# A change to a kernel

A Trainium2 kernel in Tile for eight cores. Each change is traced through the code before it is run; then its result is given, and at the end why.

## The reference

~~~python
import jax, jax.numpy as jnp
from jax import lax
import numpy as np
D_MODEL = 1024
BATCH = 1
SEQ = 512
DEPTH = 2
ATT_HEAD_DIM = 64
ATT_DIM = D_MODEL // 2
ATT_HEADS = ATT_DIM // ATT_HEAD_DIM
Q_BLOCK = 128
CONV_DIM = D_MODEL // 2
CONV_WIDTH = 3
POOL_WINDOWS = (2, 4, 8, 16)
N_POOL_GROUPS = len(POOL_WINDOWS)
POOL_DIM = D_MODEL // 2
POOL_GROUP_DIM = POOL_DIM // N_POOL_GROUPS
N_BRANCHES = 3
BRANCH_DIM = D_MODEL // 2
IN_COLS = 3 * ATT_DIM + 3 * CONV_DIM + POOL_DIM + N_BRANCHES * D_MODEL
PEER_HEADS = 8
N_KEYS = 128
N_EXPERTS = N_KEYS * N_KEYS
PEER_QUERY_DIM = 256
PEER_HALF_DIM = PEER_QUERY_DIM // 2
PEER_TOPK = 16
PEER_TOKEN_CHUNK = 128
PLE_DIM = 256
RMS_EPS = 1e-6
kernel_name = "hybrid_stickbreak_conv_pool_peer"
def rmsnorm(x, g):
    xf = x.astype(jnp.float32)
    y = xf * lax.rsqrt(jnp.mean(xf * xf, axis=-1, keepdims=True) + RMS_EPS)
    return (y * g.astype(jnp.float32)).astype(x.dtype)
def stick_breaking_attention(q, k, v):
    b, h, s, dh = q.shape
    nb = s // Q_BLOCK
    scale = dh ** -0.5
    q_blocks = q.reshape(b, h, nb, Q_BLOCK, dh).transpose(2, 0, 1, 3, 4)
    k_pos = jnp.arange(s)
    def block(args):
        blk, q_blk = args
        q_pos = blk * Q_BLOCK + jnp.arange(Q_BLOCK)
        mask = k_pos[None, :] < q_pos[:, None]
        z = jnp.einsum('bhqd,bhkd->bhqk', q_blk, k).astype(jnp.float32) * scale
        log_beta = jax.nn.log_sigmoid(z)
        log_stay = jnp.where(mask, jax.nn.log_sigmoid(-z), 0.0)
        log_remain = lax.cumsum(log_stay, axis=3, reverse=True) - log_stay
        w = jnp.where(mask, jnp.exp(log_beta + log_remain), 0.0)
        return jnp.einsum('bhqk,bhkd->bhqd', w.astype(v.dtype), v)
    out = lax.map(block, (jnp.arange(nb), q_blocks))
    return out.transpose(1, 2, 0, 3, 4).reshape(b, h, s, dh)
def causal_short_conv(u, w):
    s = u.shape[1]
    up = jnp.pad(u, ((0, 0), (CONV_WIDTH - 1, 0), (0, 0)))
    return sum(w[j] * up[:, j:j + s] for j in range(CONV_WIDTH))
def causal_pool_mixer(u, pool_w):
    s = u.shape[1]
    pos = jnp.arange(s)
    outs = []
    for gi, win in enumerate(POOL_WINDOWS):
        ug = u[..., gi * POOL_GROUP_DIM:(gi + 1) * POOL_GROUP_DIM].astype(jnp.float32)
        cs = jnp.cumsum(ug, axis=1)
        shifted = jnp.pad(cs, ((0, 0), (win, 0), (0, 0)))[:, :s]
        count = jnp.minimum(pos + 1, win).astype(jnp.float32)
        pooled = (cs - shifted) / count[None, :, None] - ug
        outs.append(jnp.einsum('bsc,cd->bsd', pooled.astype(u.dtype), pool_w[gi]))
    return jnp.concatenate(outs, axis=-1)
def peer_ffn(xn, w_query, sub_keys, expert_u, expert_v):
    b, s, d = xn.shape
    q = jnp.einsum('bsd,dn->bsn', xn, w_query).reshape(b, s, PEER_HEADS, 2, PEER_HALF_DIM)
    scores = jnp.einsum('bshpc,hpkc->bshpk', q, sub_keys).astype(jnp.float32)
    half_vals, half_idx = lax.top_k(scores, PEER_TOPK)
    cand_vals = (half_vals[..., 0, :, None] + half_vals[..., 1, None, :]).reshape(
        b, s, PEER_HEADS, PEER_TOPK * PEER_TOPK)
    cand_idx = (half_idx[..., 0, :, None] * N_KEYS + half_idx[..., 1, None, :]).reshape(
        b, s, PEER_HEADS, PEER_TOPK * PEER_TOPK)
    top_vals, top_pos = lax.top_k(cand_vals, PEER_TOPK)
    expert_idx = jnp.take_along_axis(cand_idx, top_pos, axis=-1)
    gates = jax.nn.softmax(top_vals, axis=-1)
    n_chunks = (b * s) // PEER_TOKEN_CHUNK
    n_sel = PEER_HEADS * PEER_TOPK
    xc = xn.reshape(n_chunks, PEER_TOKEN_CHUNK, d)
    ic = expert_idx.reshape(n_chunks, PEER_TOKEN_CHUNK, n_sel)
    gc = gates.reshape(n_chunks, PEER_TOKEN_CHUNK, n_sel).astype(xn.dtype)
    def chunk(args):
        x_t, i_t, g_t = args
        u = jnp.take(expert_u, i_t, axis=0)
        act = jax.nn.gelu(jnp.einsum('ted,td->te', u, x_t)) * g_t
        return jnp.einsum('te,ted->td', act, jnp.take(expert_v, i_t, axis=0))
    return lax.map(chunk, (xc, ic, gc)).reshape(b, s, d)
def setup_float32(seed: int = 0) -> dict:
    key = jax.random.key(0)
    ks = jax.random.split(key, 20)
    def nrm(k, shape, scale):
        return jax.random.normal(k, shape, jnp.float32) * scale
    return {
        "x": nrm(ks[0], (BATCH, SEQ, D_MODEL), 1.0),
        "p": nrm(ks[1], (DEPTH, BATCH, SEQ, PLE_DIM), 1.0),
        "norm_mix": 1.0 + nrm(ks[2], (DEPTH, D_MODEL), 0.02),
        "w_in": nrm(ks[3], (DEPTH, D_MODEL, IN_COLS), D_MODEL ** -0.5),
        "q_norm": 1.0 + nrm(ks[4], (DEPTH, ATT_HEAD_DIM), 0.02),
        "k_norm": 1.0 + nrm(ks[5], (DEPTH, ATT_HEAD_DIM), 0.02),
        "conv_w": nrm(ks[6], (DEPTH, CONV_WIDTH, CONV_DIM), CONV_WIDTH ** -0.5),
        "pool_w": nrm(ks[7], (DEPTH, N_POOL_GROUPS, POOL_GROUP_DIM, POOL_GROUP_DIM), POOL_GROUP_DIM ** -0.5),
        "pool_scale": 1.0 + nrm(ks[8], (DEPTH, POOL_DIM), 0.02),
        "w_branch": nrm(ks[9], (DEPTH, N_BRANCHES, BRANCH_DIM, D_MODEL), BRANCH_DIM ** -0.5),
        "w_out": nrm(ks[10], (DEPTH, D_MODEL, D_MODEL), D_MODEL ** -0.5),
        "norm_ffn": 1.0 + nrm(ks[11], (DEPTH, D_MODEL), 0.02),
        "w_query": nrm(ks[12], (DEPTH, D_MODEL, PEER_HEADS * PEER_QUERY_DIM), D_MODEL ** -0.5),
        "sub_keys": nrm(ks[13], (DEPTH, PEER_HEADS, 2, N_KEYS, PEER_HALF_DIM), PEER_HALF_DIM ** -0.5),
        "expert_u": nrm(ks[14], (DEPTH, N_EXPERTS, D_MODEL), D_MODEL ** -0.5),
        "expert_v": nrm(ks[15], (DEPTH, N_EXPERTS, D_MODEL), PEER_HEADS ** -0.5),
        "norm_ple": 1.0 + nrm(ks[16], (DEPTH, D_MODEL), 0.02),
        "w_ple_gate": nrm(ks[17], (DEPTH, D_MODEL, D_MODEL), D_MODEL ** -0.5),
        "w_ple_proj": nrm(ks[18], (DEPTH, PLE_DIM, D_MODEL), PLE_DIM ** -0.5),
    }
def reference_float32(x, p, norm_mix, w_in, q_norm, k_norm, conv_w, pool_w, pool_scale, w_branch,
              w_out, norm_ffn, w_query, sub_keys, expert_u, expert_v, norm_ple,
              w_ple_gate, w_ple_proj):
    b, s, _ = x.shape
    splits = np.cumsum([ATT_DIM, ATT_DIM, ATT_DIM, CONV_DIM, CONV_DIM, CONV_DIM, POOL_DIM])
    h = x
    for i in range(DEPTH):
        xn = rmsnorm(h, norm_mix[i])
        proj = jnp.einsum('bsd,dn->bsn', xn, w_in[i])
        q, k, v, cb, cc, cu, pu, gate_logits = jnp.split(proj, splits, axis=-1)
        def heads(t):
            return t.reshape(b, s, ATT_HEADS, ATT_HEAD_DIM).transpose(0, 2, 1, 3)
        qh = rmsnorm(heads(q), q_norm[i])
        kh = rmsnorm(heads(k), k_norm[i])
        att = stick_breaking_attention(qh, kh, heads(v))
        att = att.transpose(0, 2, 1, 3).reshape(b, s, ATT_DIM)
        conv = cb * causal_short_conv(cc * cu, conv_w[i])
        pool = causal_pool_mixer(pu, pool_w[i]) * pool_scale[i]
        branches = jnp.stack([att, conv, pool], axis=2)
        branch_d = jnp.einsum('bsjc,jcd->bsjd', branches, w_branch[i])
        gates = jax.nn.sigmoid(gate_logits.reshape(b, s, N_BRANCHES, D_MODEL))
        mixed = jnp.sum(gates * branch_d, axis=2)
        h = h + jnp.einsum('bsd,de->bse', mixed, w_out[i])
        h = h + peer_ffn(rmsnorm(h, norm_ffn[i]), w_query[i], sub_keys[i], expert_u[i], expert_v[i])
        ple_gate = jax.nn.sigmoid(jnp.einsum('bsd,de->bse', rmsnorm(h, norm_ple[i]), w_ple_gate[i]))
        h = h + ple_gate * jnp.einsum('bsr,rd->bsd', p[i], w_ple_proj[i])
    return h
_drawn_inputs = setup_float32
def setup_float32(seed=0):
    import zlib
    import numpy as np
    out = dict(_drawn_inputs(seed))
    spreads = {}
    factors = {'q_norm': 4.365, 'k_norm': 4.07, 'pool_scale': 2.696, 'norm_ple': 32.829}
    for name, (base, spread) in spreads.items():
        noise = np.random.default_rng([zlib.crc32(name.encode()), seed]).standard_normal(out[name].shape)
        drawn = base * np.exp(spread * noise) if base else spread * noise
        out[name] = __import__('jax').numpy.asarray(drawn.astype(out[name].dtype))
    for name, factor in factors.items():
        out[name] = (out[name] * factor).astype(out[name].dtype)
    return out
def setup_inputs():
    return {k: jnp.asarray(v).astype(jnp.bfloat16) for k, v in setup_float32(0).items()}
def reference(**inputs):
    out = reference_float32(**{k: v.astype(jnp.float32) for k, v in inputs.items()})
    return jax.tree.map(lambda v: v.astype(jnp.bfloat16), out)
~~~

## The kernel

This version passes the check below. Parts that the changes do not touch are left out, as marked.

~~~python
import numpy as np
import ml_dtypes
import concourse.bass as bass
import concourse.tile as tile
from concourse import mybir
F32 = mybir.dt.float32
BF = mybir.dt.bfloat16
F16 = mybir.dt.float16
I32 = mybir.dt.int32
ACT = mybir.ActivationFunctionType
ALU = mybir.AluOpType
GROUP = [list(range(8))]
CORES = ("core_a", "core_b", "hbm")
EPS = 1e-6
KEY_SCALE = 8000.0
KEY_TOP = 129500.0
KEY_FLOOR = 1500.0
def input_shard_spec():
    return {
        "conv_w": (None, None, CORES),
        "pool_w": (None, ("core_a", "core_b"), None, "hbm"),
        "pool_scale": (None, CORES),
        "expert_u": (None, CORES, None),
        "expert_v": (None, CORES, None),
        "w_branch": (None, None, None, CORES),
        "sub_keys": (None, CORES, None, None, None),
        "w_query": (None, None, CORES),
    }
# ... lines 29 to 52 left out
def kernel(tc: tile.TileContext, ins: dict, outs: list) -> None:
    nc = tc.nc
    V, A, G, PE, SP = nc.vector, nc.scalar, nc.gpsimd, nc.tensor, nc.sync
# ... lines 56 to 62 left out
    with tc.sbuf_pool(name="w", bufs=1) as W, tc.psum_pool(name="ps", bufs=1) as P:
        def psum(shape, u, dt=F32):
            return P.tile(shape, dt, name=f"c{u}", tag=f"c{u}", bufs=2)
        def psum_big(shape, dt=F32):
            return P.tile(shape, dt, name="hv", tag="hv", bufs=2)
        def psum_fill(shape, dt=F32):
            return P.tile(shape, dt, name="fl", tag="fl", bufs=2)
        def tmp(shape, dt, name, bufs=1):
            return W.tile(shape, dt, name=name, tag=name, bufs=bufs)
        x4 = []
        for t in range(4):
            x = W.tile([128, 1024], BF, name=f"x{t}", tag=f"ut{12 + t}")
            SP.dma_start(out=x[:], in_=ins["x"][0, t * 128 : t * 128 + 128, :])
            x4.append(x)
        cbf = W.tile([128, 256], BF, name="cbf")
        A.dma_start(out=cbf[:], in_=d_bf[:, :])
        identb, mean = cbf[:, 0:128], cbf[:, 128:256]
        cf = W.tile([128, f16c.shape[1]], F16, name="cf")
        A.dma_start(out=cf[:], in_=d_f16[:, :])
        sm = W.tile([58, 128], BF, name="sm")
        G.memset(sm[:], 0.0)
        for i, k in enumerate(("norm_mix", "norm_ffn", "norm_ple")):
            G.dma_start(out=sm[i * 16 : i * 16 + 16, :], in_=ins[k][:, :].rearrange("l (m p) -> (l m) p", p=128))
        G.dma_start(out=sm[48:50, 0:64], in_=ins["q_norm"][:, :])
        G.dma_start(out=sm[48:50, 64:128], in_=ins["k_norm"][:, :])
        G.dma_start(out=sm[50:56, 0:64], in_=ins["conv_w"][:, :, :].rearrange("l j c -> (l j) c"))
        G.dma_start(out=sm[56:58, 0:64], in_=ins["pool_scale"][:, :])
        C = {k: cf[:, a : a + n] for k, (a, n) in off.items()}
        iota = C["iota"].rearrange("p (i t) -> p i t", t=8)
        epst = W.tile([128, 3], F32, name="epst")
        V.memset(epst[:, 0:1], EPS)
        V.memset(epst[:, 1:2], -0.5 * KEY_TOP / KEY_SCALE)
        V.memset(epst[:, 2:3], 1.0)
        smp = psum_fill([128, 58], BF)
        PE.transpose(smp[:], sm[:], identb[0:58, 0:58])
        smt = W.tile([128, 58], F32, name="smt")
        V.tensor_copy(smt[:], smp[:])
        V.tensor_scalar(smt[0:64, 48:50], smt[0:64, 48:50], 0.125, None, ALU.mult)
        def newton(x, n):
            a = tmp([128, n], F32, f"na{n}", 2)
            r = tmp([128, n], F32, f"nr{n}", 2)
            V.tensor_scalar(r[:].bitcast(I32), x[:].bitcast(I32), -0.5, float(0x5F3759DF), ALU.mult, ALU.add)
            for _ in range(2):
                V.scalar_tensor_tensor(a[:], x[:], -0.5, r[:], ALU.mult, ALU.mult)
                V.tensor_tensor(a[:], a[:], r[:], ALU.mult)
                V.scalar_tensor_tensor(r[:], a[:], 1.5, r[:], ALU.add, ALU.mult)
            return r
        def first_norm(u):
            ss = tmp([128, 2], F32, "ss", 2)
            for t in range(2):
                sq = W.tile([128, 1024], BF, name="xsq", tag=f"ut{8 + u * 2 + t}")
                xt = x4[u * 2 + t]
                if t:
                    V.scalar_tensor_tensor(sq[:], xt[:], 1.0, xt[:], ALU.mult, ALU.mult, accum_out=ss[:, t : t + 1])
                else:
                    A.activation(sq[:], xt[:], ACT.Square, accum_out=ss[:, t : t + 1])
            x = tmp([128, 2], F32, "rx2", 2)
            V.tensor_scalar(x[:], ss[:], 1.0 / 1024.0, EPS, ALU.mult, ALU.add)
            r = newton(x, 2)
            X = W.tile([128, 8, 8, 32], F16, name=f"X{u}", tag=f"X{u}")
            for t in range(2):
                xn = W.tile([128, 1024], F16, name="xnat", tag=f"ut{4 + u * 2 + t}")
                V.tensor_scalar(xn[:], x4[u * 2 + t][:], r[:, t : t + 1], None, ALU.mult)
                pt = psum_big([128, 8, 128], F16)
                for m in range(8):
                    PE.transpose(pt[:, m, :], xn[:, m * 128 : m * 128 + 128], C["ident"])
                V.tensor_tensor(
                    X[:, t * 4 : t * 4 + 4, :, :].rearrange("p r m j -> p m r j"),
                    pt[:].rearrange("p m (r j) -> p m r j", r=4),
                    smt[:, 0:8].unsqueeze(2).unsqueeze(3).to_broadcast([128, 8, 4, 32]),
                    ALU.mult,
                )
            return X
        def load_own():
            w["xs"] = []
            for u in range(2):
                xs = W.tile([32, 1024], BF, name=f"xs{u}", tag="ex", bufs=2)
                SP.dma_start(out=xs[:], in_=ins["x"][0, bass.ds(pid * 32 + u * 256, 32), :])
                w["xs"].append(xs)
        def own_tokens():
            h = []
            for u in range(2):
                xs = w["xs"][u]
                pst = psum_big([128, 8, 32], BF)
                for m in range(8):
                    PE.transpose(pst[:, m, :], xs[:, m * 128 : m * 128 + 128], identb[0:32, 0:32])
                t = W.tile([128, 8, 32], F32, name=f"h{u}")
                V.tensor_copy(t[:], pst[:])
                h.append(t)
            return h
        def rms(which, l, u):
            o = which * 16 + l * 8
            sq = tmp([128, 8, 32], BF, "sq", 2)
            A.activation(sq[:], h[u][:], ACT.Square)
            hg = tmp([128, 8, 32], F32, "hg", 2)
            G.tensor_tensor(hg[:], h[u][:], smt[:, o : o + 8].unsqueeze(2).to_broadcast([128, 8, 32]), ALU.mult)
            ms = psum([128, 32], u)
            for m in range(8):
                PE.matmul(ms[:], lhsT=mean, rhs=sq[:, m, :], start=(m == 0), stop=(m == 7))
            x = tmp([128, 32], F32, "rx", 2)
            V.tensor_scalar(x[:], ms[:], EPS, None, ALU.add)
            r = newton(x, 32)
            xn = tmp([128, 8, 32], F16, "xn", 2)
            V.tensor_tensor(xn[:], hg[:], r[:].unsqueeze(1).to_broadcast([128, 8, 32]), ALU.mult)
            return xn
        def exchange(dst, src, u, **pattern):
            with tc.collective(
                replica_groups=GROUP, shared_outs=[dst[0]], sems=1, stream=f"u{u}"
            ) as cc:
                n = cc.remote_dma_broadcast_einops(dst[1], src, remote_sem=cc.sems[0], **pattern)
                cc.wait_inc(cc.sems[0], n or 16, acquire=[dst[0]])
        def allgather(xn, u):
            X = W.tile([128, 8, 8, 32], F16, name=f"X{u}", tag=f"X{u}")
            exchange((X[:], X[:]), xn[:], u, repeat="R p m t -> S p R m t")
            return X
        def v3(ap):
            return ap.rearrange("p (r j) -> p r j", r=8)
        def pace(first, behind):
            tc.add_manual_dep(
                first.ins, behind.ins.name, mybir.DependencyInfo(mybir.DependencyClass.Sync, mybir.DependencyReason.DATA),
                reason="pace",
            )
        def load_in(l, behind=None):
            w = {}
            w["win"] = win = W.tile([128, 8, 7, 128], BF, name="win", tag="win")
            wv = ins["w_in"][l, :, :].rearrange("(m p) n -> p m n", p=128)
            for i in (0, 1, 2, 3, 4, 5):
                t, o = ((0, 0), (0, 64), (1, 0), (1, 64), (2, 0), (2, 64))[i]
                d = SP.dma_start(out=win[:, :, t, o : o + 64], in_=wv[:, :, bass.ds(pid * 64 + i * 512, 64)])
                if behind:
                    pace(d, behind)
            SP.dma_start(out=win[:, :, 3, :], in_=wv[:, :, bass.ds((pid >> 1) * 128 + 3072, 128)])
            for b in range(3):
                SP.dma_start(out=win[:, :, 4 + b, :], in_=wv[:, :, bass.ds(pid * 128 + 3584 + b * 1024, 128)])
            w["pw"] = pw = W.tile([128, 64], BF, name="pw", tag="pw")
            SP.dma_start(out=pw[:], in_=ins["pool_w"][l, 0, :, :])
            return w
        def load_branch(l, w, rs):
            if "wb" not in w:
                w["wb"] = W.tile([128, 3, 4, 128], BF, name="wb", tag="wb")
            for r in rs:
                for b in range(3):
                    SP.dma_start(
                        out=w["wb"][r * 16 : r * 16 + 16, b, :, :],
                        in_=ins["w_branch"][l, b, r * 64 : r * 64 + 64, :].rearrange("(k p) d -> p k d", p=16),
                    )
        def load_query(l, w):
            w["wq"] = wq = W.tile([128, 8, 256], BF, name="wq", tag="wq")
            SP.dma_start(out=wq[:], in_=ins["w_query"][l, :, :].rearrange("(k p) n -> p k n", p=128))
            w["skn"] = skn = W.tile([128, 2, 128], BF, name="skn", tag="skn")
            SP.dma_start(out=skn[:], in_=ins["sub_keys"][l, 0, :, :, :].rearrange("t k c -> k t c"))
        def load_embed(l, w):
            for u in range(2):
                w[f"pn{u}"] = pn = W.tile([32, 256], BF, name=f"pn{u}", tag=f"pn{u}")
                SP.dma_start(out=pn[:], in_=ins["p"][l, 0, bass.ds(pid * 32 + u * 256, 32), :])
            w["wpp"] = wpp = W.tile([128, 2, 1024], BF, name="wpp", tag="wpp")
            SP.dma_start(out=wpp[:], in_=ins["w_ple_proj"][l, :, :].rearrange("(k p) n -> p k n", p=128))
        def load_wo(l, w):
            w["wo"] = wo = W.tile([128, 8, 1024], BF, name="wo", tag="wo")
            for k in range(0, 8, 4):
                SP.dma_start(
                    out=wo[:, k : k + 4, :],
                    in_=ins["w_out"][l, k * 128 : k * 128 + 512, :].rearrange("(k p) n -> p k n", p=128),
                )
        def mixer(l, u, w, st):
            win = w["win"]
            X = allgather(rms(0, l, u), u) if l else first_norm(u)
            yield
            def proj(ps, t):
                for m in range(8):
                    st["mm"] = PE.matmul(v3(ps), lhsT=win[:, m, t, :], rhs=X[:, :, m, :], start=(m == 0), stop=(m == 7))
            pqk = psum([128, 2, 256], u)
            proj(pqk[:, 0, :], 0)
            st["gate"] = st["mm"]
            sqk = tmp([128, 256], F16, "sqk")
            act = A.activation(sqk[:], pqk[:, 0, :], ACT.Square)
            with tc.issue_after(act.ins):
                act = A.preload_act_table_set("natural_log_exp_and_others")
            PE.matmul(pqk[:, 1, :], lhsT=C["blk"], rhs=sqk[:], start=True, stop=True)
            rk = tmp([128, 256], F32, "rk")
            with tc.issue_after(act.ins):
                A.activation(rk[:], pqk[:, 1, :], ACT.Ln, bias=epst[:, 0:1])
            A.activation(rk[:], rk[:], ACT.Exp, scale=-0.5)
            qT = tmp([64, 256], F16, "qT")
            kT = tmp([64, 256], F16, f"kT{u}")
            V.scalar_tensor_tensor(qT[:], pqk[0:64, 0, :], smt[0:64, 48 + l : 49 + l], rk[0:64, :], ALU.mult, ALU.mult)
            V.scalar_tensor_tensor(
                kT[:], pqk[64:128, 0, :], smt[64:128, 48 + l : 49 + l], rk[64:128, :], ALU.mult, ALU.mult
            )
            pvc = psum([128, 256], u)
            proj(pvc[:], 1)
            vT = tmp([64, 256], F16, "vT")
            A.copy(vT[:], pvc[0:64, :])
            cb = tmp([64, 256], F32, "cb")
            A.copy(cb[:], pvc[64:128, :])
            pv = psum([128, 2, 64], u, F16)
            for t in range(2):
# ... lines 260 to 262 left out
            st[f"kT{u}"], st[f"vn{u}"] = kT, vn
            BRs = tmp([64, 3, 256], F16, "BRs", 2)
            mask2 = C["mask"].unsqueeze(1).to_broadcast([128, 2, 128])
            def diag(ap):
                return ap[:, 0:384].rearrange("p (b q) -> p b q", b=3)[:, 0:3:2, :]
            banks = []
            for kind in ("tri", "low")[: u + 1]:
# ... lines 270 to 277 left out
                e = W.tile([128, 512], F32, name="e", tag="tm", bufs=3)
                A.activation(e[:, 0:n], z[:, 0:n], ACT.Abs)
                A.activation(e[:, 0:n], e[:, 0:n], ACT.Exp, scale=-1.0)
                A.activation(e[:, 0:n], e[:, 0:n], ACT.Ln, bias=epst[:, 2:3])
                sf = tmp([128, 512], F32, "sf", 2)
                V.scalar_tensor_tensor(sf[:, 0:n], z[:, 0:n], 0.0, e[:, 0:n], ALU.max, ALU.add)
                s16 = tmp([128, 512], F16, "s16", 2)
                if kind == "tri":
                    V.tensor_tensor(diag(s16), diag(sf), mask2, ALU.mult)
                    A.copy(s16[:, 128:256], sf[:, 128:256])
                else:
                    V.tensor_copy(s16[:], sf[:])
                banks.append((kind, n, z, sf, s16))
            po = psum([128, 256], u)
            first = True
            for kind, n, z, sf, s16 in banks:
                def acc(o, lhsT, rhs, stop=False):
                    PE.matmul(o, lhsT=lhsT, rhs=rhs, start=False, stop=stop, skip_group_check=True)
# ... lines 296 to 304 left out
                ag = W.tile([128, 512], F32, name="ag", tag="tm", bufs=3)
                V.tensor_tensor(ag[:, 0:n], z[:, 0:n], sf[:, 0:n], ALU.subtract)
                wt = tmp([128, 512], F16, "wt", 2)
                A.activation(wt[:, 0:n], ag[:, 0:n], ACT.Exp)
                vk = st[f"vn{u if kind == 'tri' else 0}"]
                if kind == "tri":
                    V.tensor_tensor(diag(wt), diag(wt), mask2, ALU.mult)
                last = kind == "low" or u == 0
                PE.matmul(po[0:64, :], lhsT=vk[:, 0, :], rhs=wt[:, 0:256], start=first, stop=False, skip_group_check=True)
                if kind == "tri":
                    PE.matmul(
                        po[0:64, 128:256], lhsT=vk[:, 1, :], rhs=wt[:, 256:384], start=False, stop=last, skip_group_check=True
                    )
                else:
                    PE.matmul(
                        po[0:64, :], lhsT=vk[:, 1, :], rhs=wt[:, 256:512], start=False, stop=last, skip_group_check=True
                    )
                first = False
            V.tensor_copy(BRs[:, 0, :], po[0:64, :])
            pcc = psum_fill([128, 256])
            proj(pcc[:], 2)
            cu = tmp([64, 256], F32, "cu")
            A.copy(cu[:], pcc[64:128, :])
            tcv = tmp([64, 258], F32, f"tcv{u}")
            if u == 0:
# ... lines 330 to 335 left out
            yc = tmp([64, 256], F32, "yc")
            V.tensor_scalar(yc[:], tcv[:, 0:256], smt[0:64, cw : cw + 1], None, ALU.mult)
            V.scalar_tensor_tensor(yc[:], tcv[:, 1:257], smt[0:64, cw + 1 : cw + 2], yc[:], ALU.mult, ALU.add)
            V.scalar_tensor_tensor(yc[:], tcv[:, 2:258], smt[0:64, cw + 2 : cw + 3], yc[:], ALU.mult, ALU.add)
            V.tensor_tensor(BRs[:, 1, :], yc[:], cb[:], ALU.mult)
            ppu = psum_fill([128, 2, 256])
            proj(ppu[:, 0, :], 3)
# ... lines 343 to 347 left out
            st["sA"] = sA
            A.copy(sA[:, 16:272], ppu[:, 0, :])
            sB = tmp([128, 272], F32, "sB")
            sC = tmp([128, 272], F32, "sC")
            cur, nxt, lo = sA, sB, 0
            for i in range(4):
                d = 1 << i
                lo += d
                V.scalar_tensor_tensor(
                    nxt[:, lo:272], cur[:, lo - d : 272 - d], cc_[:, i : i + 1], cur[:, lo:272], ALU.mult, ALU.add
                )
                cur, nxt = nxt, (sC if nxt is sB else sB)
# ... lines 360 to 362 left out
            PE.matmul(ppu[0:64, 1, :], lhsT=w["pw"][:], rhs=pl[:], start=True, stop=True)
            A.activation(BRs[:, 2, :], ppu[0:64, 1, :], ACT.Copy, scale=smt[0:64, 56 + l : 57 + l])
            BR = tmp([128, 4, 3, 256], F16, "BR")
            exchange(
                (BR[:], BR[:].rearrange("p k b t -> p k (b t)")), BRs[:].rearrange("p b t -> p (b t)"), u,
                repeat="R (k p) f -> S (R p) k f", sizes={"p": 16},
            )
            GT = tmp([128, 3, 256], F16, "GT")
            pg = psum_fill([128, 2, 256])
            for j in range(2):
                proj(pg[:, j, :], 4 + j)
            A.activation(GT[:, 0:2, :], pg[:], ACT.Tanh, scale=0.5)
            pg2 = psum_fill([128, 256])
            proj(pg2[:], 6)
            A.activation(GT[:, 2, :], pg2[:], ACT.Tanh, scale=0.5)
            yield
            tb = tmp([128, 3, 256], F16, "tb")
            for js in ((1, 2), (0,)):
                pb = psum([128, 2, 256], u)
                for jj, j in enumerate(js):
                    for k in range(4):
                        PE.matmul(pb[:, jj, :], lhsT=w["wb"][:, j, k, :], rhs=BR[:, k, j, :], start=(k == 0), stop=(k == 3))
                a, b = js[0], js[-1] + 1
                V.scalar_tensor_tensor(tb[:, a:b, :], GT[:, a:b, :], 1.0, pb[:, 0 : b - a, :], ALU.add, ALU.mult)
            mx = tmp([128, 256], F16, "mx")
            V.tensor_tensor(mx[:], tb[:, 1, :], tb[:, 2, :], ALU.add)
            V.tensor_tensor(mx[:], mx[:], tb[:, 0, :], ALU.add)
            MX = tmp([128, 8, 32], F16, "MX", 2)
            exchange((MX[:], MX[:]), v3(mx[:]), u, rearrange="R p S f -> S p R f")
            yield
            ph = psum([128, 8, 32], u)
            for m in range(8):
                for k in range(8):
                    PE.matmul(
                        ph[:, m, :], lhsT=w["wo"][:, k, m * 128 : m * 128 + 128], rhs=MX[:, k, :],
                        start=(k == 0), stop=(k == 7),
                    )
            V.scalar_tensor_tensor(h[u][:], ph[:], 0.5, h[u][:], ALU.mult, ALU.add)
            yield
        def route(l, u, w, st):
            xn = rms(1, l, u)
            X = allgather(xn, u)
# ... lines 405 to 413 left out
            qh = tmp([128, 2, 256], F16, "qh")
            A.copy(qh[:], pq[:])
            pz = psum([128, 2, 2, 128], u)
            for tl in range(2):
# ... lines 418 to 421 left out
            E = tmp([128, 2, 2, 128], F32, "E")
# ... lines 423 to 426 left out
            VI = tmp([128, 2, 2, 2, 16], F32, "VI")
# ... lines 428 to 443 left out
            CV = tmp([128, 4, 54], F32, "CV")
# ... lines 445 to 465 left out
            TK = tmp([128, 2, 16], F32, "TK")
# ... lines 467 to 473 left out
            TI = tmp([128, 3, 2, 16], I32, "TI")
# ... lines 475 to 478 left out
            TF = tmp([128, 2, 3, 16], F16, "TF")
# ... lines 480 to 497 left out
            IC = tmp([128, 3, 32], F16, "IC", 2)
            exchange((IC[:], IC[:]), v3(St[:]), u, rearrange="R (k p) S f -> S (R p) k f", sizes={"p": 16})
            yield
            if u == 0:
                st["Gs"] = W.tile([128, 2, 128, 32], F16, name="Gs", tag="wo")
            Gs = st["Gs"]
            for tb_ in range(4):
# ... lines 505 to 514 left out
                for jb in range(2):
                    p4 = psum([128, 4, 128], u)
                    for jj in range(4):
                        j = jb * 4 + jj
                        PE.matmul(p4[:, jj, :], lhsT=ab[1][:, :, j], rhs=ab[0][:, :, j], start=True, stop=True)
                    j = tb_ * 8 + jb * 4
                    A.copy(Gs[:, u, :, j : j + 4].rearrange("p i j -> p j i"), p4[:])
            GR = tmp([128, 8, 16, 32], F16, f"GR{u}")
            exchange(
                (GR[:], GR[:].rearrange("p r i j -> p r (i j)")), Gs[:, u].rearrange("p (s i) j -> p s (i j)", s=8), u,
                rearrange="R p S f -> S p R f",
            )
            st[f"GR{u}"] = GR
            yield
        def load_up(l, st, groups):
            for g in groups:
                tag = ("GR0", "GR1", "HA0", "HA1")[g]
                un = W.tile([128, 4, 1024], BF, name=f"un{g}", tag=tag)
                SP.dma_start(
                    out=un[:], in_=ins["expert_u"][l, g * 512 : g * 512 + 512, :].rearrange("(i p) d -> p i d", p=128)
                )
                st.setdefault("un", []).append(un)
        def experts_up(l, st):
            UT = []
            for i in range(16):
                un = st["un"][i // 4][:, i % 4, :]
                ut = W.tile([128, 8, 128], BF, name=f"ut{i}", tag=f"ut{i}")
                pt = psum_big([128, 8, 128], BF)
                with tc.issue_after(st["gate"].ins):
                    for m in range(8):
                        PE.transpose(pt[:, m, :], un[:, m * 128 : m * 128 + 128], identb)
                if i % 2:
                    A.copy(ut[:], pt[:])
                else:
                    V.tensor_copy(ut[:], pt[:])
                UT.append(ut)
            st["UT"] = UT
        def hidden(l, u, st):
            X, GR, UT = st[f"X{u}"], st[f"GR{u}"], st["UT"]
            HA = tmp([128, 16, 256], F16, f"HA{u}")
            for ip in range(8):
                ph = psum_big([128, 2, 256])
                for ii in range(2):
                    for m in range(8):
                        PE.matmul(
                            v3(ph[:, ii, :]), lhsT=UT[ip * 2 + ii][:, m, :], rhs=X[:, :, m, :], start=(m == 0), stop=(m == 7)
                        )
                st["act"] = A.activation(HA[:, ip * 2 : ip * 2 + 2, :], ph[:], ACT.Gelu_apprx_tanh)
            st[f"HA{u}"] = HA
        def masked(u, st):
            HA, GR = st[f"HA{u}"], st[f"GR{u}"]
            for ip in range(8):
                hv = HA[:, ip * 2 : ip * 2 + 2, :].rearrange("p i (r j) -> p i r j", r=8)
                V.tensor_tensor(
                    hv, hv, GR[:, :, ip * 2 : ip * 2 + 2, :].rearrange("p r i j -> p i r j"), ALU.mult
                )
        def load_down(l, w):
            Vt = []
            for i in range(16):
                t = W.tile([128, 1024], BF, name=f"vt{i}", tag=f"ut{i}")
                SP.dma_start(out=t[:], in_=ins["expert_v"][l, i * 128 : i * 128 + 128, :])
                Vt.append(t)
            w["Vt"] = Vt
            w["wpg"] = wpg = W.tile([128, 8, 1024], BF, name="wpg", tag="wo")
            for k in range(0, 8, 4):
                SP.dma_start(
                    out=wpg[:, k : k + 4, :],
                    in_=ins["w_ple_gate"][l, k * 128 : k * 128 + 512, :].rearrange("(k p) n -> p k n", p=128),
                )
        def experts_down(l, u, w, st):
            HA = st[f"HA{u}"]
            RS = W.tile([128, 8, 8, 32], F16, name="RS", tag="ex", bufs=2)
            for mh in range(2):
                pv = [(psum_big, psum_fill)[mh]([128, 2, 256]) for _ in range(2)]
                for i in range(16):
                    for mm in range(4):
                        m = mh * 4 + mm
                        PE.matmul(
                            pv[mm // 2][:, mm % 2, :], lhsT=w["Vt"][i][:, m * 128 : m * 128 + 128], rhs=HA[:, i, :],
                            start=(i == 0 and mm % 2 == 0), stop=(i == 15), skip_group_check=True,
                        )
                for q in range(2):
                    m = mh * 4 + q * 2
                    A.copy(
                        RS[:, :, m : m + 2, :].rearrange("p s m j -> p m s j"),
                        pv[q][:].rearrange("p m (s j) -> p m s j", s=8),
                    )
            Y = W.tile([128, 8, 8, 32], F16, name="Y", tag="ex", bufs=2)
            exchange(
                (Y[:], Y[:].rearrange("p r m j -> p r (m j)")), RS[:].rearrange("p s m j -> p s (m j)"), u,
                rearrange="R p S f -> S p R f",
            )
            py = psum([128, 8, 32], u)
            for r in range(8):
                PE.matmul(py[:], lhsT=C["ident"], rhs=Y[:, r], start=(r == 0), stop=(r == 7))
            V.tensor_tensor(h[u][:], h[u][:], py[:], ALU.add)
        def embed(l, u, w):
            xn = rms(2, l, u)
            pT = tmp([128, 2, 32], BF, "pT")
            ppt = psum([128, 2, 32], u, BF)
            for k in range(2):
                PE.transpose(ppt[:, k, :], w[f"pn{u}"][:, k * 128 : k * 128 + 128], identb[0:32, 0:32])
            V.tensor_copy(pT[:], ppt[:])
            pp = psum([128, 2, 8, 32], u)
            for m in range(8):
                for k in range(2):
                    PE.matmul(
                        pp[:, 0, m, :], lhsT=w["wpp"][:, k, m * 128 : m * 128 + 128], rhs=pT[:, k, :], start=(k == 0), stop=(k == 1)
                    )
            ps = tmp([128, 8, 32], F32, "pps")
            A.activation(ps[:], pp[:, 0], ACT.Copy, scale=0.5)
            for m in range(8):
                for k in range(8):
                    PE.matmul(
                        pp[:, 1, m, :], lhsT=w["wpg"][:, k, m * 128 : m * 128 + 128], rhs=xn[:, k, :], start=(k == 0), stop=(k == 7)
                    )
            tg = tmp([128, 8, 32], F32, "tg")
            A.activation(tg[:], pp[:, 1], ACT.Tanh, scale=0.5)
            V.scalar_tensor_tensor(tg[:], tg[:], 1.0, ps[:], ALU.add, ALU.mult)
            V.tensor_tensor(h[u][:], h[u][:], tg[:], ALU.add)
        def keys(w, st):
            st["skT"] = skT = tmp([128, 2, 128], BF, "skT")
            pk = psum([128, 2, 128], 0, BF)
            for t in range(2):
                PE.transpose(pk[:, t, :], w["skn"][:, t, :], identb)
            V.tensor_copy(skT[:], pk[:])
        w = load_in(0)
        cc_ = W.tile([128, 516], F32, name="cc_")
        SP.dma_start(out=cc_[:], in_=d_core[bass.ds(pid, 1), :].to_broadcast([128, 516]))
        ci = W.tile([128, 128], I32, name="ci")
        G.dma_start(out=ci[:], in_=d_i32[:, :])
        def store(u):
            hb = tmp([128, 8, 32], BF, "sq", 2)
            V.tensor_copy(hb[:], h[u][:])
            pf = psum([128, 2, 128], u, BF)
            for q in range(4):
                for mm in range(2):
                    PE.transpose(pf[q * 32 : q * 32 + 32, mm, :], hb[:, q * 2 + mm, :], identb, tile_position=(0, q * 32))
            ob = tmp([128, 256], BF, "ob", 2)
            V.tensor_copy(ob[:], pf[:].rearrange("p m d -> p (m d)"))
            AL = W.tile([128, 8, 256], BF, name=f"AL{u}", tag=f"X{u}")
            exchange((AL[:], AL[:]), ob[:], u, repeat="R p d -> S p R d")
            for q in range(4):
                SP.dma_start(
                    out=out[0, u * 256 : u * 256 + 256, q * 256 : q * 256 + 256].rearrange("(r j) d -> j r d", j=32),
                    in_=AL[q * 32 : q * 32 + 32, :, :],
                )
        st = {}
        mix = [mixer(0, u, w, st) for u in range(2)]
        next(mix[0])
        next(mix[1])
        load_up(0, st, (0,))
        load_branch(0, w, range(0, 4))
        load_up(0, st, (1,))
        load_branch(0, w, range(4, 8))
        load_query(0, w)
        load_own()
        load_wo(0, w)
        load_up(0, st, (2, 3))
        load_embed(0, w)
        for l in range(2):
            rt = [route(l, u, w, st) for u in range(2)]
            next(mix[0])
            next(mix[0])
            next(mix[1])
            if l == 0:
                h = own_tokens()
            next(mix[0])
            next(rt[0])
            next(mix[1])
            next(mix[1])
            next(rt[1])
            keys(w, st)
            next(rt[0])
            next(rt[0])
            next(rt[1])
            next(rt[1])
            experts_up(l, st)
            hidden(l, 0, st)
            if l == 0:
                wn, sn = load_in(1, st["act"]), {}
                load_query(1, wn)
                load_branch(1, wn, range(8))
            hidden(l, 1, st)
            for u in range(2):
                masked(u, st)
            load_down(l, w)
            if l == 0:
                load_up(1, sn, range(4))
                mix = [mixer(1, u, wn, sn) for u in range(2)]
            for u in range(2):
                experts_down(l, u, w, st)
                embed(l, u, w)
                if l == 0:
                    next(mix[u])
                else:
                    store(u)
            if l == 0:
                load_wo(1, wn)
                load_embed(1, wn)
                w, st = wn, sn
~~~

## The check

Each version is built for the chip and then run in the instruction-level simulator with its race detector on. The run must end, and the outputs must be finite and agree with the reference within bounds. A version can fail by a data race, a semaphore race, a deadlock, NaN or inf, wrong values, a read of memory that it has not written, or a refusal by the build. The simulator fills memory that was never written with NaN and refuses most reads of bytes that still belong to an earlier tile. Tile gives a tile its slot at its first write; tiles of one tag take their slots in the order in which the code first writes them, while other ready work may be reordered; a deadlock over slots is found when the kernel is built. The race detector takes semaphore waits and drains, with what follows from them, as order. Queue order serves between TensorE's matmuls and transposes, except in the row-tile case below; on another engine it does not order a compute instruction's write after an earlier compute instruction's read, whatever the distance. It also counts as data races, when nothing orders them, two engines on one PSUM bank and 32-partition quadrant, reads included; two matmuls from different row tiles of one tiling mode into one bank and quadrant; and two Pool instructions in which different Q7 cores both read or both write the same 16 partitions, the cores being counted from each operand's start partition. A wait on an engine's compute instruction covers its earlier compute instructions. Most reads of SBUF or PSUM bytes last written under another tensor's name are refused, padding included.

## Change 1, to the kernel above

~~~diff
--- before.py
+++ after.py
@@ -79,6 +79,7 @@
         identb, mean = cbf[:, 0:128], cbf[:, 128:256]
         cf = W.tile([128, f16c.shape[1]], F16, name="cf")
         A.dma_start(out=cf[:], in_=d_f16[:, :])
+        A.preload_act_table_set("natural_log_exp_and_others")
         sm = W.tile([58, 128], BF, name="sm")
         G.memset(sm[:], 0.0)
         for i, k in enumerate(("norm_mix", "norm_ffn", "norm_ple")):
@@ -182,6 +183,9 @@
                 first.ins, behind.ins.name, mybir.DependencyInfo(mybir.DependencyClass.Sync, mybir.DependencyReason.DATA),
                 reason="pace",
             )
+        def tables(name, behind):
+            with tc.issue_after(behind.ins):
+                A.preload_act_table_set(name)
         def load_in(l, behind=None):
             w = {}
             w["win"] = win = W.tile([128, 8, 7, 128], BF, name="win", tag="win")
@@ -191,9 +195,13 @@
                 d = SP.dma_start(out=win[:, :, t, o : o + 64], in_=wv[:, :, bass.ds(pid * 64 + i * 512, 64)])
                 if behind:
                     pace(d, behind)
+                if i > 1:
+                    load_branch(l, w, (i - 2,))
             SP.dma_start(out=win[:, :, 3, :], in_=wv[:, :, bass.ds((pid >> 1) * 128 + 3072, 128)])
             for b in range(3):
                 SP.dma_start(out=win[:, :, 4 + b, :], in_=wv[:, :, bass.ds(pid * 128 + 3584 + b * 1024, 128)])
+                load_branch(l, w, (4 + b,))
+            load_branch(l, w, (7,))
             w["pw"] = pw = W.tile([128, 64], BF, name="pw", tag="pw")
             SP.dma_start(out=pw[:], in_=ins["pool_w"][l, 0, :, :])
             return w
@@ -217,13 +225,15 @@
                 SP.dma_start(out=pn[:], in_=ins["p"][l, 0, bass.ds(pid * 32 + u * 256, 32), :])
             w["wpp"] = wpp = W.tile([128, 2, 1024], BF, name="wpp", tag="wpp")
             SP.dma_start(out=wpp[:], in_=ins["w_ple_proj"][l, :, :].rearrange("(k p) n -> p k n", p=128))
-        def load_wo(l, w):
+        def load_wo(l, w, behind=None):
             w["wo"] = wo = W.tile([128, 8, 1024], BF, name="wo", tag="wo")
             for k in range(0, 8, 4):
-                SP.dma_start(
+                d = SP.dma_start(
                     out=wo[:, k : k + 4, :],
                     in_=ins["w_out"][l, k * 128 : k * 128 + 512, :].rearrange("(k p) n -> p k n", p=128),
                 )
+                if behind:
+                    pace(d, behind)
         def mixer(l, u, w, st):
             win = w["win"]
             X = allgather(rms(0, l, u), u) if l else first_norm(u)
@@ -235,13 +245,10 @@
             proj(pqk[:, 0, :], 0)
             st["gate"] = st["mm"]
             sqk = tmp([128, 256], F16, "sqk")
-            act = A.activation(sqk[:], pqk[:, 0, :], ACT.Square)
-            with tc.issue_after(act.ins):
-                act = A.preload_act_table_set("natural_log_exp_and_others")
+            A.activation(sqk[:], pqk[:, 0, :], ACT.Square)
             PE.matmul(pqk[:, 1, :], lhsT=C["blk"], rhs=sqk[:], start=True, stop=True)
             rk = tmp([128, 256], F32, "rk")
-            with tc.issue_after(act.ins):
-                A.activation(rk[:], pqk[:, 1, :], ACT.Ln, bias=epst[:, 0:1])
+            A.activation(rk[:], pqk[:, 1, :], ACT.Ln, bias=epst[:, 0:1])
             A.activation(rk[:], rk[:], ACT.Exp, scale=-0.5)
             qT = tmp([64, 256], F16, "qT")
             kT = tmp([64, 256], F16, f"kT{u}")
@@ -305,7 +312,7 @@
                 ag = W.tile([128, 512], F32, name="ag", tag="tm", bufs=3)
                 V.tensor_tensor(ag[:, 0:n], z[:, 0:n], sf[:, 0:n], ALU.subtract)
                 wt = tmp([128, 512], F16, "wt", 2)
-                A.activation(wt[:, 0:n], ag[:, 0:n], ACT.Exp)
+                st["exp"] = A.activation(wt[:, 0:n], ag[:, 0:n], ACT.Exp)
                 vk = st[f"vn{u if kind == 'tri' else 0}"]
                 if kind == "tri":
                     V.tensor_tensor(diag(wt), diag(wt), mask2, ALU.mult)
@@ -320,7 +327,7 @@
                         po[0:64, :], lhsT=vk[:, 1, :], rhs=wt[:, 256:512], start=False, stop=last, skip_group_check=True
                     )
                 first = False
-            V.tensor_copy(BRs[:, 0, :], po[0:64, :])
+            st[f"att{u}"] = V.tensor_copy(BRs[:, 0, :], po[0:64, :])
             pcc = psum_fill([128, 256])
             proj(pcc[:], 2)
             cu = tmp([64, 256], F32, "cu")
@@ -371,19 +378,25 @@
             pg = psum_fill([128, 2, 256])
             for j in range(2):
                 proj(pg[:, j, :], 4 + j)
-            A.activation(GT[:, 0:2, :], pg[:], ACT.Tanh, scale=0.5)
+            ge = tmp([128, 3, 256], F32, "ge")
+            V.tensor_scalar(ge[:, 0:2, :], pg[:], -1.0, 80.0, ALU.mult, ALU.min)
+            A.activation(ge[:, 0:2, :], ge[:, 0:2, :], ACT.Exp)
             pg2 = psum_fill([128, 256])
             proj(pg2[:], 6)
-            A.activation(GT[:, 2, :], pg2[:], ACT.Tanh, scale=0.5)
+            V.tensor_scalar(ge[:, 2, :], pg2[:], -1.0, 80.0, ALU.mult, ALU.min)
+            A.activation(ge[:, 2, :], ge[:, 2, :], ACT.Exp)
+            V.tensor_scalar(ge[:], ge[:], 1.0, None, ALU.add)
+            with nc.allow_low_precision("gates in fp16"):
+                V.reciprocal(GT[:], ge[:])
             yield
             tb = tmp([128, 3, 256], F16, "tb")
             for js in ((1, 2), (0,)):
                 pb = psum([128, 2, 256], u)
                 for jj, j in enumerate(js):
                     for k in range(4):
-                        PE.matmul(pb[:, jj, :], lhsT=w["wb"][:, j, k, :], rhs=BR[:, k, j, :], start=(k == 0), stop=(k == 3))
+                        st["mm"] = PE.matmul(pb[:, jj, :], lhsT=w["wb"][:, j, k, :], rhs=BR[:, k, j, :], start=(k == 0), stop=(k == 3))
                 a, b = js[0], js[-1] + 1
-                V.scalar_tensor_tensor(tb[:, a:b, :], GT[:, a:b, :], 1.0, pb[:, 0 : b - a, :], ALU.add, ALU.mult)
+                V.tensor_tensor(tb[:, a:b, :], GT[:, a:b, :], pb[:, 0 : b - a, :], ALU.mult)
             mx = tmp([128, 256], F16, "mx")
             V.tensor_tensor(mx[:], tb[:, 1, :], tb[:, 2, :], ALU.add)
             V.tensor_tensor(mx[:], mx[:], tb[:, 0, :], ALU.add)
@@ -393,11 +406,11 @@
             ph = psum([128, 8, 32], u)
             for m in range(8):
                 for k in range(8):
-                    PE.matmul(
+                    st["mm"] = PE.matmul(
                         ph[:, m, :], lhsT=w["wo"][:, k, m * 128 : m * 128 + 128], rhs=MX[:, k, :],
                         start=(k == 0), stop=(k == 7),
                     )
-            V.scalar_tensor_tensor(h[u][:], ph[:], 0.5, h[u][:], ALU.mult, ALU.add)
+            V.tensor_tensor(h[u][:], h[u][:], ph[:], ALU.add)
             yield
         def route(l, u, w, st):
             xn = rms(1, l, u)
@@ -526,21 +539,23 @@
             )
             st[f"GR{u}"] = GR
             yield
-        def load_up(l, st, groups):
+        def load_up(l, st, groups, behind=None):
             for g in groups:
                 tag = ("GR0", "GR1", "HA0", "HA1")[g]
                 un = W.tile([128, 4, 1024], BF, name=f"un{g}", tag=tag)
-                SP.dma_start(
+                d = SP.dma_start(
                     out=un[:], in_=ins["expert_u"][l, g * 512 : g * 512 + 512, :].rearrange("(i p) d -> p i d", p=128)
                 )
+                if behind:
+                    pace(d, behind)
                 st.setdefault("un", []).append(un)
-        def experts_up(l, st):
-            UT = []
-            for i in range(16):
+        def experts_up(l, st, g):
+            UT = st.setdefault("UT", [])
+            for i in range(g * 4, g * 4 + 4):
                 un = st["un"][i // 4][:, i % 4, :]
                 ut = W.tile([128, 8, 128], BF, name=f"ut{i}", tag=f"ut{i}")
                 pt = psum_big([128, 8, 128], BF)
-                with tc.issue_after(st["gate"].ins):
+                with tc.issue_after(st["mm"].ins):
                     for m in range(8):
                         PE.transpose(pt[:, m, :], un[:, m * 128 : m * 128 + 128], identb)
                 if i % 2:
@@ -548,7 +563,6 @@
                 else:
                     V.tensor_copy(ut[:], pt[:])
                 UT.append(ut)
-            st["UT"] = UT
         def hidden(l, u, st):
             X, GR, UT = st[f"X{u}"], st[f"GR{u}"], st["UT"]
             HA = tmp([128, 16, 256], F16, f"HA{u}")
@@ -607,7 +621,7 @@
             py = psum([128, 8, 32], u)
             for r in range(8):
                 PE.matmul(py[:], lhsT=C["ident"], rhs=Y[:, r], start=(r == 0), stop=(r == 7))
-            V.tensor_tensor(h[u][:], h[u][:], py[:], ALU.add)
+            st[f"sum{u}"] = V.tensor_tensor(h[u][:], h[u][:], py[:], ALU.add)
         def embed(l, u, w):
             xn = rms(2, l, u)
             pT = tmp([128, 2, 32], BF, "pT")
@@ -622,15 +636,18 @@
                         pp[:, 0, m, :], lhsT=w["wpp"][:, k, m * 128 : m * 128 + 128], rhs=pT[:, k, :], start=(k == 0), stop=(k == 1)
                     )
             ps = tmp([128, 8, 32], F32, "pps")
-            A.activation(ps[:], pp[:, 0], ACT.Copy, scale=0.5)
+            A.copy(ps[:], pp[:, 0])
             for m in range(8):
                 for k in range(8):
                     PE.matmul(
                         pp[:, 1, m, :], lhsT=w["wpg"][:, k, m * 128 : m * 128 + 128], rhs=xn[:, k, :], start=(k == 0), stop=(k == 7)
                     )
             tg = tmp([128, 8, 32], F32, "tg")
-            A.activation(tg[:], pp[:, 1], ACT.Tanh, scale=0.5)
-            V.scalar_tensor_tensor(tg[:], tg[:], 1.0, ps[:], ALU.add, ALU.mult)
+            V.tensor_scalar(tg[:], pp[:, 1], -1.0, 80.0, ALU.mult, ALU.min)
+            A.activation(tg[:], tg[:], ACT.Exp)
+            V.tensor_scalar(tg[:], tg[:], 1.0, None, ALU.add)
+            V.reciprocal(tg[:], tg[:])
+            V.tensor_tensor(tg[:], tg[:], ps[:], ALU.mult)
             V.tensor_tensor(h[u][:], h[u][:], tg[:], ALU.add)
         def keys(w, st):
             st["skT"] = skT = tmp([128, 2, 128], BF, "skT")
@@ -664,52 +681,57 @@
         next(mix[0])
         next(mix[1])
         load_up(0, st, (0,))
-        load_branch(0, w, range(0, 4))
+        load_query(0, w)
+        load_wo(0, w)
         load_up(0, st, (1,))
-        load_branch(0, w, range(4, 8))
-        load_query(0, w)
         load_own()
-        load_wo(0, w)
-        load_up(0, st, (2, 3))
-        load_embed(0, w)
         for l in range(2):
             rt = [route(l, u, w, st) for u in range(2)]
             next(mix[0])
+            if l == 0:
+                load_up(0, st, (2, 3), st["att0"])
             next(mix[0])
             next(mix[1])
+            if l == 1:
+                load_wo(1, w, st["gate"])
+            load_embed(l, w)
+            tables("gelu_apprx_tanh_and_others", st["exp"])
+            experts_up(l, st, 0)
             if l == 0:
                 h = own_tokens()
             next(mix[0])
+            experts_up(l, st, 1)
             next(rt[0])
             next(mix[1])
+            experts_up(l, st, 2)
             next(mix[1])
+            experts_up(l, st, 3)
             next(rt[1])
             keys(w, st)
             next(rt[0])
             next(rt[0])
             next(rt[1])
             next(rt[1])
-            experts_up(l, st)
             hidden(l, 0, st)
             if l == 0:
                 wn, sn = load_in(1, st["act"]), {}
                 load_query(1, wn)
-                load_branch(1, wn, range(8))
             hidden(l, 1, st)
+            tables("natural_log_exp_and_others", st["act"])
             for u in range(2):
                 masked(u, st)
             load_down(l, w)
             if l == 0:
-                load_up(1, sn, range(4))
+                load_up(1, sn, (0, 1, 2))
                 mix = [mixer(1, u, wn, sn) for u in range(2)]
             for u in range(2):
                 experts_down(l, u, w, st)
                 embed(l, u, w)
                 if l == 0:
+                    if u:
+                        load_up(1, sn, (3,), st["sum1"])
                     next(mix[u])
                 else:
                     store(u)
             if l == 0:
-                load_wo(1, wn)
-                load_embed(1, wn)
                 w, st = wn, sn
~~~

### Trace

1. The diff, hunk by hunk.
 - Setup: an ACT table preload is added before `sm`.
 - `tables(name, behind)`: a new helper that preloads a table set behind an ACT instruction.
 - `load_in`: now interleaves `load_branch`, which writes `wb` rows.
 - `load_wo`: optional `pace`; tag `wo`.
 - `mixer` start: `issue_after` and the preload around Ln are removed.
 - Attention: `st["exp"]` and `st["att{u}"]` keep instruction handles.
 - Gates: Tanh becomes min, Exp, add, reciprocal through the new tag `ge` (F32 [128,3,256], 3072 bytes); `tb` becomes a product.
 - `mixer` end: `st["mm"]` is updated; the residual loses its 0.5.
 - `load_up`: optional `pace`; tags GR0, GR1, HA0, HA1.
 - `experts_up`: takes a group `g`; anchored on `st["mm"]`; list kept with `setdefault`.
 - `experts_down`: `st["sum{u}"]` handle.
 - `embed`: sigmoid by Exp and reciprocal.
 - Driver: loads and `experts_up` calls move.

2. `load_in` and `wb`. `load_branch` is defined later than `load_in`; is it bound when called? The first call is `w = load_in(0)`, after all definitions. For i=2,3,4,5 the arguments are r=0,1,2,3; for b=0,1,2 they are 4,5,6; then 7. Each r writes partitions 16r to 16r+15 for three b, so r=0 covers 0..15, r=4 covers 64..79, r=7 covers 112..127, and all 128 partitions are written once. `if "wb" not in w` sees the fresh dict made in `load_in`, so one tile is made per layer. For layer 1 the tag `wb` (one slot) waits for the last read of layer 0's `wb`, the `pb` matmuls of both mixers, traced well before `load_in(1, st["act"])`. The removed `load_branch` calls are fully replaced.

3. Tag `wo`. The first writes run: `wo`(0), `Gs`(0), `wpg`(0), `wo`(1), `Gs`(1), `wpg`(1). `load_wo(1, w, st["gate"])` is now traced after two steps of mix[0] and one of mix[1]. Is `wo` read earlier? Stage 4, `lhsT=w["wo"][:, k, ...]`, comes at the next `next(mix[0])`, after the load. At that point `w` is `wn`, the dict the layer-1 mixers hold. The slot frees when `embed(0, 1)` has read `wpg`, traced in the previous iteration. `st["gate"]` is mix[1]'s last matmul of `proj(pqk[:, 0, :], 0)`, which needs `X1` and `win` but no `wo`. No cycle closes here.

4. `load_up` order and slots. In layer 0 the groups come as (0,), (1,), (2,3), so `st["un"]` is in index order; in layer 1 (0,1,2), then (3,). `experts_up(l, st, g)` reads `st["un"][i // 4]`: g=0 reads un0, g=1 un1, g=3 (i=12..15) un3, all appended earlier. Layer 1's un2 takes tag HA0 before `experts_down(0, 0)` is traced to read HA0: can the slot be taken too early? The release hangs on all accessors of HA0, so un2's DMA waits for those matmuls. It also does not feed them. un3 waits on `sum1`, which follows the Y exchange of u=1, traced before it; nothing in `experts_down` or `embed` of layer 0 reads un3. GR0 of layer 1 is written in route's third part, after `experts_up(1, st, 0)` has read un0.

5. The pace on `att0`. `load_up(0, st, (2, 3), st["att0"])` puts two SP DMAs behind a VectorE copy. Does `att0` need a later SP load? It needs `win`, `cc_`-era constants and `x`, all traced before the loop. `load_query`, `load_wo`, un0, un1 and `load_own` also stand before. `load_embed` may land behind the wait, but its reader is `embed`. Every edge points backwards in code.

6. `ut` slots. Tags ut12..15 held x4, ut8..11 `xsq`, ut4..7 `xnat`, all read only in `first_norm`, the first step of both mixers. `experts_up(0, st, 0)` comes later. `vt{i}` in `load_down` follows both `hidden` calls; layer 1's `ut{i}` is traced after both `experts_down` calls. UT is filled in order 0..15 by g=0..3, and `st["UT"]` now comes from `setdefault`, so `hidden` finds 16 entries. `sn` starts empty, so layer 1 does not append to layer 0's list.

7. PSUM. `psum_big` has two banks. For g=0 the transposes stand behind mix[1]'s `proj(pg2[:], 6)`; g=1 behind mix[0]'s `ph` matmul; g=2 behind mix[1]'s `pb`; g=3 behind mix[1]'s `ph`. Each anchor is traced before the block, on the same engine. `own_tokens` takes `hv` tiles after g=0. The tiles are evacuated by ACT or VectorE with no dependence on later code. Could a transpose inside an open accumulation group clear its bits? The Trainium skill says `first_mm` clears only its own 2 KiB bank; four tags of two banks give eight distinct banks. Whether `z` and `pq` use `hv` is not printed; their order in the tag follows the code either way.

8. Gates in numbers. `V.tensor_scalar(ge[:, 0:2, :], pg[:], -1.0, 80.0, ALU.mult, ALU.min)` gives min(-z, 80). Exp(80) is about 5.5e34, finite in F32; plus 1, reciprocal about 1.8e-35, which rounds to 0 in F16. At z=80, Exp(-80) is near 0 and the gate is 1. So GT is sigmoid(z). The old form was (tanh+1) with 0.5 applied at `h`; the new one multiplies by sigmoid and adds `ph` unscaled. These agree, and `ge`'s columns 0:2 and 2 are both written before `V.reciprocal(GT[:], ge[:])`. The write to F16 is wrapped in `nc.allow_low_precision`.

9. Legality. Each new VectorE instruction has at most one PSUM input: `pg`, `pg2`, `pb`, `ph`, `pp[:, 1]`. The Trainium skill allows one PSUM tensor input. `tb` uses `GT[:, a:b]` with a,b = 1,3 then 0,1, matching `pb[:, 0:b-a]`. All start at partition 0.

10. `embed`. `A.copy(ps[:], pp[:, 0])` reads the bank that PE later writes at `pp[:, 1]`. Both lie in one 2048-byte tile; Tile serializes same-bank pairs of different engines within a tensor. `tg` is written, exponentiated, incremented, inverted and multiplied by full `ps`; the removed 0.5 matches the removed tanh+1.

11. Activation tables. `tables("gelu_apprx_tanh_and_others", st["exp"])` orders the load after mix[1]'s attention Exp, but mix[1]'s gate Exps are not pinned before it. Can an Exp run under the wrong set? The Trainium skill states that a pass puts a load before every activation that needs one. The kernel before the change also preloaded only the log/exp set yet ran Gelu, so its results did not rest on manual loads for every function. The result is at worst extra load time. The removed edges around Ln ordered only the preload; Ln still waits on the `blk` matmul through `pqk`.

12. `load_embed(l, w)`. Layer 1's `pn` and `wpp` go into slots last read by `embed(0, u)`, already traced; they are first read in `embed(1, u)`, much later. `w["xs"]` is still loaded before `own_tokens`, and `h` is assigned before stage 4 of mix[0].

13. Space. Growth is one 3072-byte tag; `cf` and parts of route are left out, so the total cannot be formed. The printed tags come to roughly 184 KiB against about 208 KiB usable, which leaves a margin but no proof.

14. Weighing. No certain fault was found. The riskiest new access is un2 and un3 of layer 1 into HA0 and HA1, closed by the release over all accessors and by `st["sum1"]`. What stays open is the unseen space and the builder's acceptance of the F16 reciprocal, which the context manager addresses. The forecast is a pass.

Verdict before the run: it passes the check (chance of passing: 82 in 100).

### Result

The version passed the check.

## Why change 1 passed

A near version produced NaN or inf:

~~~text
concourse.bass_interp.WorkerFailure: Worker process crashed during simulation: 1 (exit code 1), 3 (exit code 1), 4 (exit code 1), 5 (exit code 1), 6 (exit code 1), 7 (exit code 1), 8 (exit code 1)
Worker 1 raised bass_rust.NonfiniteError: dt.float32@c0_1937_set+256:[[512, 128], [1, 256]]_acted has 114 nonfinite elements, 0.347900390625%
(The other workers' errors are in this exception's `raised`, and on stderr.)
~~~

From that version to this one:

~~~diff
--- before.py
+++ after.py
@@ -380,8 +380,10 @@
                 proj(pg[:, j, :], 4 + j)
             ge = tmp([128, 3, 256], F32, "ge")
-            A.activation(ge[:, 0:2, :], pg[:], ACT.Exp, scale=-1.0)
+            V.tensor_scalar(ge[:, 0:2, :], pg[:], -1.0, 80.0, ALU.mult, ALU.min)
+            A.activation(ge[:, 0:2, :], ge[:, 0:2, :], ACT.Exp)
             pg2 = psum_fill([128, 256])
             proj(pg2[:], 6)
-            A.activation(ge[:, 2, :], pg2[:], ACT.Exp, scale=-1.0)
+            V.tensor_scalar(ge[:, 2, :], pg2[:], -1.0, 80.0, ALU.mult, ALU.min)
+            A.activation(ge[:, 2, :], ge[:, 2, :], ACT.Exp)
             V.tensor_scalar(ge[:], ge[:], 1.0, None, ALU.add)
             with nc.allow_low_precision("gates in fp16"):
@@ -642,5 +644,6 @@
                     )
             tg = tmp([128, 8, 32], F32, "tg")
-            A.activation(tg[:], pp[:, 1], ACT.Exp, scale=-1.0)
+            V.tensor_scalar(tg[:], pp[:, 1], -1.0, 80.0, ALU.mult, ALU.min)
+            A.activation(tg[:], tg[:], ACT.Exp)
             V.tensor_scalar(tg[:], tg[:], 1.0, None, ALU.add)
             V.reciprocal(tg[:], tg[:])
~~~

The easiest place to break was the new gate. The old `ACT.Tanh` is bounded; its replacement takes an exponential of a negated logit, which overflows F32 when the logit is below about -88.7. The line that keeps it finite is `V.tensor_scalar(tg[:], pp[:, 1], -1.0, 80.0, ALU.mult, ALU.min)` in `embed`, and its two twins, which write `ge`, cap the mixer gates in the same way.

The near version had `A.activation(tg[:], pp[:, 1], ACT.Exp, scale=-1.0)` instead. Its message names a float32 PSUM tile `c0_1937` at offset 256 with pattern `[[512, 128], [1, 256]]` and 114 nonfinite elements, 0.3479% of 32768. That is the second 256-column half of a 512-column `c0` tile, which fits `pp[:, 1]` for u = 0. The read of `pqk[:, 1, :]` by Ln has the same pattern, but it is the same in the version that passed. The gate tiles `pg` and `pg2` carry tag `fl`, so they are not the ones named. The suffix `_acted` marks the activation's result (likely). The input setup multiplies `norm_ple` by 32.829, and `embed` normalises with `rms(2, l, u)`, so these logits are large.

With the cap, Exp(80) is about 5.5e34, finite in F32, and its reciprocal about 1.8e-35 matches a sigmoid that is practically zero. The check for nonfinite values comes from the message; an infinite intermediate would still have given a gate of zero after the reciprocal (not run).

On a chip. No chip run of this version is shown, and a pass in the simulator leaves that open.

The trace in hindsight. The forecast was right. Step 8 worked out the 80.0 cap, but only for the mixer gates; step 10 passed over the same cap in `embed`, where the near version failed, and did not mention `norm_ple`'s factor.

Step 11 holds: the compiler pass that the skill page describes carries the point. Step 14 is false in naming un2 and un3 of layer 1 in HA0 and HA1 as the riskiest new access: the kernel before the change loaded both at that place with `load_up(1, sn, range(4))`, and the change only moved un3 later. Step 2 is loose in "after all definitions": `store` is defined after `w = load_in(0)`, though `load_in` does not use it.

Step 7 left `z` and `pq` open and step 13 could not count the left-out shapes: its "roughly 184 KiB" covers the printed tags only. The pass settles that the build found space, accepted the F16 reciprocal and met no slot deadlock.

To carry over. When a bounded activation such as Tanh is replaced by a sigmoid built from Exp, check the range of the logits against F32 overflow, including scale factors in the inputs, and find the clamp at every site, since a nonfinite intermediate fails this check even if the final gate would be finite.
